# RMS normalisation with gamma, then projection by a 512×768 weight matrix

A Trainium2 kernel in Tile, and a series of changes to it. Each change is traced through the code, then its result is given.

The kernel flattens `x` to 16384 rows and treats them as 128 tiles of 128 rows, two tiles per turn of the main loop. GpSimd casts rows to bfloat16. TensorE transposes most tiles through PSUM while VectorE turns the rest in 32×32 blocks, and TensorE multiplies them by a weight copy that already carries `gamma`. ScalarE squares and sums each row into `ssq`, `root` turns the sums into `rstd`, and `finish_tile` multiplies each PSUM accumulator by its `rstd` column into the `ot` ring, which SP stores. All instructions but a few closing ones go into one list with named cells for the memory they read and write. `Order.emit` derives from that list the waits and semaphore counts of every entry but the last store, which is issued after it under Tile, and every wait refers to an earlier entry.

## The reference

~~~python
import numpy as np
def setup_inputs():
    batch, seq, dim, out_dim = 16, 1024, 512, 768
    return {
        "x": np.random.randn(batch, seq, dim).astype(np.float32),
        "gamma": np.ones(dim, dtype=np.float32),
        "weight": np.random.randn(dim, out_dim).astype(np.float32) * 0.1,
        "eps": np.float32(1e-5),
    }
def reference(x: np.ndarray, gamma: np.ndarray, weight: np.ndarray,
              eps: float) -> np.ndarray:
    rms = np.sqrt(np.mean(x ** 2, axis=-1, keepdims=True) + eps)
    x_norm = x / rms * gamma
    return np.matmul(x_norm, weight).astype(np.float32)
import numpy as _np_drawn
_drawn = setup_inputs
def setup_inputs():
    _np_drawn.random.seed(186132697)
    return _drawn()
~~~

## The kernel

This version passes the check below.

~~~python
from contextlib import ExitStack
import concourse.bass as bass
import concourse.tile as tile
from concourse import bass_utils, mybir
from concourse._compat import with_exitstack
from concourse import _compat as _cc
_cc.warn_once_per_call_stack = lambda *a, **k: None
if hasattr(_cc, "log"):
    _cc.log.warn_once_per_call_stack = lambda *a, **k: None
F32 = mybir.dt.float32
BF16 = mybir.dt.bfloat16
AF = mybir.ActivationFunctionType
P = 128
WIDE = 512
class Order:
    def __init__(self, tc):
        self.tc, self.ops = tc, []
    def add(self, proc, engine, issue, reads=(), writes=()):
        self.ops.append((proc, engine, issue, list(reads), list(writes)))
    def transfer(self, engine, issue, reads=(), writes=()):
        self.add(None, engine, issue, reads, writes)
    def emit(self):
        nc = self.tc.nc
        streams = {id(e): n for n, e in enumerate((nc.tensor, nc.vector, nc.scalar, nc.gpsimd, nc.sync))}
        writer, readers = {}, {}
        known = [dict() for _ in streams]
        clocks, needs, place, slot_of, slots = [], [], [], {}, []
        count = [0] * len(streams)
        for n, (proc, engine, _, reads, writes) in enumerate(self.ops):
            at = streams[id(engine)]
            if proc is None:
                me, turn = ("transfer", n), 1
            else:
                count[at] += 1
                me, turn = at, count[at]
            written = {writer[cell] for cell in reads + writes if cell in writer}
            read = {d for cell in writes for d in readers.get(cell, ())}
            need = []
            for d in sorted(written | read, reverse=True):
                who, when = place[d]
                if who == me and (engine is nc.tensor or d not in written):
                    continue
                if known[at].get(who, 0) < when:
                    need.append(d)
                    for k, v in clocks[d].items():
                        known[at][k] = max(known[at].get(k, 0), v)
            if proc is None:
                free = [k for k, d in enumerate(slots) if known[at].get(("transfer", d), 0)]
                if free:
                    slots[free[0]] = n
                else:
                    slots.append(n)
                slot_of[n] = ("slot", slots.index(n))
            clock = dict(known[at])
            clock[me] = turn
            place.append((me, turn))
            clocks.append(clock)
            needs.append(need)
            for cell in reads:
                readers.setdefault(cell, []).append(n)
            for cell in writes:
                writer[cell], readers[cell] = n, []
        awaited = {d for need in needs for d in need}
        seen = {who for clock in known for who in clock}
        last = [n for n, (me, _) in enumerate(place) if me not in seen and not isinstance(me, int)]
        sems, marks, done = {}, {}, {}
        for n in range(len(self.ops)):
            me = slot_of.get(n, place[n][0])
            if n in slot_of or n in awaited:
                if me not in sems:
                    sems[me] = self.tc.alloc_semaphore(f"done{len(sems)}")
                done[me] = done.get(me, 0) + (16 if n in slot_of else 1)
                marks[n] = (sems[me], done[me])
        for n, (proc, engine, issue, _, _) in enumerate(self.ops[:-1]):
            for d in needs[n]:
                engine.wait_ge(*marks[d])
            ins = issue()
            if n in marks:
                ins.then_inc(marks[n][0], 16 if n in slot_of else 1)
        return [marks[n] for n in last if n < len(self.ops) - 1], self.ops[-1][2]
@with_exitstack
def kernel_body(
    ctx: ExitStack,
    tc: tile.TileContext,
    x: bass.AP,
    gamma: bass.AP,
    weight: bass.AP,
    eps: float,
    out: bass.AP,
):
    nc = tc.nc
    PE, DVE, ACT, POOL, SP = nc.tensor, nc.vector, nc.scalar, nc.gpsimd, nc.sync
    order = Order(tc)
    def run(engine, issue, reads=(), writes=()):
        order.add(1, engine, issue, reads, writes)
    x = x.flatten_outer_dims()
    out = out.flatten_outer_dims()
    N, D = x.shape
    _, O = out.shape
    K = D // P
    NT = N // P
    NP = NT // 2
    XG, OG = 16, 8
    FIRST, START, LEAD = 2 * XG, 4, 14
    XTS, OTS, JKS = 3, 4, 10
    def stretches(group, parts):
        first, size, i = {}, {}, 0
        for g in range(NT // group):
            for n in parts.get(g, [group]):
                for t in range(i, i + n):
                    first[t], size[t] = i, n
                i += n
        return first, size
    last = NT // OG - 1
    x_first, x_size = stretches(OG, {0: [4, 4]})
    o_first, o_size = stretches(OG, {0: [1, 1, 2, 4], last - 1: [4, 4], last: [4, 2, 2]})
    def rows(ap, i, n):
        base, t = (i - i % OG, OG) if OG <= i < XG else (x_first[i], x_size[i]) if i < OG else (i - i % XG, XG) if i < 2 * XG else (i - i % (2 * XG), 2 * XG)
        return ap[base * P:(base + t) * P, :].rearrange("(p t) d -> p t d", t=t)[:, i - base:i - base + n, :]
    def sb(name, shape, dtype):
        return nc.alloc_sbuf_tensor(name, shape, dtype).ap()
    w_bf = sb("w_bf", [P, K, O], BF16)
    eps_sb = sb("eps_sb", [P, 1], F32)
    ident_f = sb("ident_f", [P, P], F32)
    g_sb = sb("g_sb", [P, 2, 2], F32)
    xt = [sb(f"xt{n}", [P, XG, D], F32) for n in range(2)]
    xb = [sb(f"xb{n}", [P, 8, D], BF16) for n in range(2)]
    jk = [sb(f"jk{n}", [P, D], BF16) for n in range(JKS)]
    xT = [sb(f"xT{n}", [P, 2, 2, P, 2], BF16) for n in range(XTS)]
    xq = sb("xq", [P, 4, D], BF16)
    xTq = sb("xTq", [P, 4, 2, P, 2], BF16)
    ot = [sb(f"ot{n}", [P, OG, O], F32) for n in range(OTS)]
    ssq = sb("ssq", [P, NT], F32)
    rstd = sb("rstd", [P, NT], F32)
    w_f32 = ot[-1][:, :K, :]
    warm = ot[-1][:, K, :].bitcast(BF16)[:, :WIDE]
    g_row = ot[-1][:2, K + 1, :2 * P].rearrange("h (w c) -> h w c", c=2)
    opening = [("w_f", k) for k in range(K)] + ["warm", "g_row"]
    psum = nc.alloc_psum_tensor("ps", [P, 8 * WIDE], F32).ap()
    ops = [psum[:, 2 * WIDE * n:2 * WIDE * (n + 1)] for n in range(3)]
    tp = [psum[:, WIDE * n:WIDE * (n + 1)].rearrange("p (t h m) -> p t h m", t=2, h=2) for n in (6, 7)]
    def cells(name, slot, i, n=1):
        return [(name, slot, t) for t in range(i, i + n)]
    def x_of(i, n=1):
        return xt[i // XG % 2][:, i % XG:i % XG + n, :], cells("x", i // XG % 2, i % XG, n)
    def load(i):
        dst, to = x_of(i, x_size[i])
        queue = SP if i < FIRST else ACT
        order.transfer(queue, lambda: queue.dma_start(out=dst, in_=rows(x, i, x_size[i])), writes=to)
    starts = [i for i in range(NT) if x_first[i] == i]
    def load_until(i):
        while starts and starts[0] < i:
            load(starts.pop(0))
    def cast(i, n=1):
        src, of = x_of(i, n)
        s = i // 8 % 2
        run(POOL, lambda: POOL.tensor_copy(out=xb[s][:, i % 8:i % 8 + n, :], in_=src), of, cells("xb", s, i % 8, n))
    squares = [0]
    def square(i):
        src, of = x_of(i)
        n = squares[0] % JKS
        squares[0] += 1
        run(ACT, lambda: ACT.activation(out=jk[n], in_=src[:, 0, :], func=AF.Square, accum_out=ssq[:, i:i + 1]),
            of, [("jk", n), ("ssq", i)])
    def root(i, n):
        s = slice(i, i + n)
        run(ACT, lambda: ACT.activation(out=ssq[:, s], in_=ssq[:, s], func=AF.Sqrt, scale=1.0 / D, bias=eps_sb),
            [("ssq", t) for t in range(i, i + n)] + ["eps"], [("rms", i)])
        run(DVE, lambda: DVE.reciprocal(out=rstd[:, s], in_=ssq[:, s]), [("rms", i)],
            [("rstd", t) for t in range(i, i + n)])
    def norms(i, n):
        for t in range(n):
            square(i + t)
        root(i, n)
    NORM_GROUPS = [(5, 2), (7, 4)] + [(f, 4) for f in range(11, NP - 5, 4)] + [(NP - 5, 5)]
    norm_end = {f + s - 1: (2 * f, 2 * s) for f, s in NORM_GROUPS}
    norm_turns = {3: [5], 4: [6], 5: [7, 8], 6: [9, 10], **{j: [j + 4] for j in range(7, NP - 6)}, NP - 6: [NP - 2, NP - 1]}
    def norms_of_group(j):
        square(2 * j)
        square(2 * j + 1)
        if j in norm_end:
            root(*norm_end[j])
    def bank(j, t):
        return (j + t) % 2 if j < 3 else j % 2
    def transpose_word(j, t, h):
        s, b = j // 4 % 2, bank(j, t)
        words = xb[s].rearrange("p a d -> p (a d)").bitcast(F32)
        lo = (j % 4 * 2 + t) * (D // 2) + h * P
        run(PE, lambda: PE.transpose(out=tp[b][:, t, h, :], in_=words[:, lo:lo + P], identity=ident_f),
            cells("xb", s, j % 4 * 2 + t) + ["ident"], [("tp", b)])
    xT_of = {}
    def evac(j, t=0, n=2):
        b = bank(j, t)
        src = tp[b].rearrange("p t h m -> p t (h m)").bitcast(BF16)
        dst = xT[j % XTS].rearrange("p t h m c -> p t (h m c)")
        run(DVE, lambda: DVE.tensor_copy(out=dst[:, t:t + n, :], in_=src[:, t:t + n, :]),
            [("tp", b)], cells("xT", j % XTS, t, n))
        for a in range(t, t + n):
            xT_of[2 * j + a] = (xT[j % XTS][:, a], [("xT", j % XTS, a)])
    def transpose_tile(i):
        for h in range(2):
            transpose_word(i // 2, i % 2, h)
        evac(i // 2, i % 2, 1)
    B = 32
    quad_moves = []
    def quad_of(j):
        return j // 2 if (2 * j) % XG >= XG - 4 and 2 * j >= XG else None
    def cast_quad(q):
        src, of = x_of(4 * q, 4)
        run(POOL, lambda: POOL.tensor_copy(out=xq, in_=src), of, ["xq"])
        for t in range(4):
            xT_of[4 * q + t] = (xTq[:, t], [("xTq", n) for n in range((P // B) ** 2)])
        words = xq.rearrange("p t d -> p (t d)").bitcast(F32).rearrange("p (a w) -> p a w", w=P)
        turned = xTq.rearrange("p t h m c -> p (t h m c)").bitcast(F32).rearrange("p (a m) -> p a m", m=P)
        for tokens in range(0, P, B):
            for features in range(0, P, B):
                quad_moves.append((turned[features:features + B, :, tokens:tokens + B],
                                   words[tokens:tokens + B, :, features:features + B], len(quad_moves)))
    def move(dst, src, n):
        run(DVE, lambda: DVE.transpose(out=dst, in_=src), ["xq"], [("xTq", n)])
    def move_quad(n):
        for _ in range(min(n, len(quad_moves))):
            move(*quad_moves.pop(0))
    def scale(engine, dst, src, r, reads, writes):
        if engine is ACT:
            run(ACT, lambda: ACT.mul(out=dst, in_=src, mul=r), reads, writes)
        else:
            run(DVE, lambda: DVE.tensor_single_scalar(out=dst, in_=src, scalar=r, op=mybir.AluOpType.mult), reads, writes)
    turns = iter(range(NT + 1))
    def accumulator():
        return next(turns) % 3
    def store(i):
        first, n = o_first[i], o_size[i]
        s = first // OG % OTS
        if i == first + n - 1:
            src = ot[s][:, first % OG:first % OG + n, :]
            order.transfer(SP, lambda: SP.dma_start(out=rows(out, first, n), in_=src), reads=cells("ot", s, first % OG, n))
    def hold(lhsT, of):
        run(PE, lambda: PE.ldweights(lhsT), of)
    def product(dst, lhsT, rhs, start, stop, reads, writes):
        run(PE, lambda: PE.add_instruction(mybir.InstMatmult(
            name=nc.get_next_instruction_name(), engine=mybir.EngineType.PE,
            ins=[PE.lower_ap(rhs), PE.lower_ap(lhsT)], outs=[PE.lower_ap(dst)],
            start_tensor_calc=start, stop_tensor_calc=stop, tile_size=(P, P), tile_position=(0, 0), ldweights=False)),
            reads, writes)
    def matmuls(i, a, ks, feed=None):
        block, of = xT_of[i]
        for k in ks:
            lhsT = block[:, k // 2, :, k % 2]
            hold(lhsT, of)
            for half, lo, hi in ((0, 0, WIDE), (1, WIDE, O)):
                product(ops[a][:, lo:hi], lhsT, w_bf[:, k, lo:hi], k == 0, k == K - 1,
                        of + [("w", k, half)], [("ops", a, half)])
            if feed:
                feed()
    def finish_tile(i, a, engine):
        s = i // OG % OTS
        before = [("ot", s, i % OG - 1)] if i == o_first[i] + o_size[i] - 1 else []
        scale(engine, ot[s][:, i % OG, :], ops[a][:, :O], rstd[:, i:i + 1],
              [("ops", a, 0), ("ops", a, 1), ("rstd", i)] + before, [("ot", s, i % OG)] + (opening if i == OG * (OTS - 1) else []))
        store(i)
    def feeder(pairs, gaps, alone=False):
        queue = [(j, t, h) for j in pairs for t in range(2) for h in range(2)]
        calls = iter(gaps)
        def feed():
            for _ in range(next(calls)):
                j, t, h = queue.pop(0)
                transpose_word(j, t, h)
                if alone and h == 1:
                    evac(j, t, 1)
                elif (t, h) == (1, 1):
                    evac(j)
        return feed
    order.transfer(ACT, lambda: ACT.dma_start(out=g_row, in_=gamma.rearrange("(h w c) -> h w c", w=P, c=2)), writes=["g_row"])
    run(ACT, lambda: ACT.preload_act_table(AF.Sqrt))
    wv = weight.rearrange("(h w c) o -> w h (c o)", w=P, c=2)
    def load_weights(h):
        order.transfer(SP, lambda: SP.dma_start(out=w_f32[:, 2 * h:2 * h + 2, :].rearrange("p c o -> p (c o)"), in_=wv[:, h, :]),
                       writes=[("w_f", 2 * h), ("w_f", 2 * h + 1)])
    load_until(4)
    load_weights(0)
    load_weights(1)
    load_until(FIRST)
    run(DVE, lambda: DVE.memset(warm, 0.0), [], ["warm"])
    run(DVE, lambda: DVE.memset(eps_sb, float(eps)), [], ["eps"])
    run(POOL, lambda: POOL.memset(ident_f, 0.0), [], ["ident"])
    run(POOL, lambda: POOL.affine_select(out=ident_f, in_=ident_f, compare_op=mybir.AluOpType.not_equal, fill=1.0, base=0,
                                         pattern=[[-1, P]], channel_multiplier=1), ["ident"], ["ident"])
    spare = accumulator()
    def warm_up(n):
        hold(warm[:, :P], ["warm"])
        for _ in range(n):
            product(ops[spare][:, :WIDE], warm[:, :P], warm, True, True, ["warm"], [("ops", spare, 0)])
    def weights(k, engine, lo=0, hi=O):
        halves = [half for half in range(2) if lo <= half * WIDE < hi]
        scale(engine, w_bf[:, k, lo:hi], w_f32[:, k, lo:hi], g_sb[:, k % 2, k // 2:k // 2 + 1],
              [("w_f", k), "g"], [("w", k, half) for half in halves])
    def turn_gamma(c):
        run(PE, lambda: PE.transpose(out=tp[0][:, 0, 0, 2 * c:2 * c + 2], in_=g_row[:, :, c], identity=ident_f[:2, :2]),
            ["g_row", "ident"], [("tp", 0)])
    warm_up(6)
    for c in range(2):
        turn_gamma(c)
    run(DVE, lambda: DVE.tensor_copy(out=g_sb.rearrange("p c h -> p (c h)"), in_=tp[0][:, 0, 0, :4]), [("tp", 0)], ["g"])
    cast(0)
    cast(1)
    cast(2, 2)
    norms(0, 2)
    warm_up(2)
    transpose_tile(0)
    transpose_tile(1)
    warm_up(2)
    weights(0, DVE, 0, WIDE)
    weights(0, DVE, WIDE, O)
    weights(1, ACT)
    acc = [accumulator() for _ in range(2)]
    for i in range(2):
        matmuls(i, acc[i], [0, 1])
    weights(2, DVE)
    weights(3, ACT)
    norms(2, 2)
    cast(4, 2)
    matmuls(0, acc[0], [2, 3])
    finish_tile(0, acc[0], ACT)
    matmuls(1, acc[1], [2, 3], feeder([1], [2, 2], alone=True))
    finish_tile(1, acc[1], DVE)
    cast(6, 2)
    mid, one, two, both = ([0, 0, 1, 1, 0, 1, 1, 0], [1, 1, 0, 1, 1, 0, 0, 0], [1, 0, 1, 0, 1, 0, 1, 0],
                           [1, 1, 1, 1, 1, 1, 1, 1])
    for j in range(1, NP):
        if j in (1, 2):
            cast(4 * j + 4, 4)
        elif j % 8 == 4 and j + 4 < NP:
            cast(2 * j + 8, 8)
        elif j % 8 == 6 and j + 2 < NP:
            cast(2 * j + 12, 4)
        if (2 * j + 2) % XG == 0 and 2 * j + 2 < NT:
            cast_quad((2 * j + 2 + XG - 4) // 4)
        elif 2 * j >= XG:
            move_quad(3)
        if j < 4:
            norms(2 * j + 2, 2)
        for pair in norm_turns.get(j, []):
            norms_of_group(pair)
        if j == START or j > START and (j + LEAD) % 4 == 0:
            load_until(2 * XG + OG if j == START else 2 * (j + LEAD) + OG)
        if j < 3:
            feed = feeder([j + 1], mid if j == 1 else one, alone=j == 1)
        elif j == 3:
            feed = feeder([4, 5], both)
        elif j + 2 < NP and quad_of(j + 2) is None:
            feed = feeder([j + 2], two)
        else:
            feed = None
        for i, engine in ((2 * j, ACT), (2 * j + 1, DVE)):
            a = accumulator()
            matmuls(i, a, range(K), feed)
            finish_tile(i, a, engine)
    with tc.tile_critical():
        left, last_store = order.emit()
    with tc.tile_critical() as others:
        for sem, count in left:
            ACT.wait_ge(sem, count)
    behind = SP.nop().ins
    ordered = mybir.DependencyInfo(mybir.DependencyClass.NoSync, mybir.DependencyReason.SCHED_ONLY)
    tc.add_manual_dep(behind, others.name, ordered)
    ins = last_store().ins
    tc.add_manual_dep(ins, behind.name, ordered)
    tc.declare_no_dep(ins, others, reason="ScalarE only waits for the stores ahead of the last")
_INS = ['x', 'gamma', 'weight', 'eps']
_OUTS = [((16, 1024, 768), 'float32')]
_NUMBERS = {'eps': 9.999999747378752e-06}
def kernel(**inputs):
    import numpy as _np
    import concourse.bacc as _bacc
    import concourse.tile as _tile
    from concourse import mybir as _mybir
    from concourse.bass_utils import run_bass_kernel_spmd as _run
    nc = _bacc.Bacc("TRN2", target_bir_lowering=False, num_devices=1)
    arrays, args = {}, []
    for name in _INS:
        if name in _NUMBERS:
            args.append(_NUMBERS[name])
            continue
        a = _np.ascontiguousarray(inputs[name])
        if a.dtype.kind in "iu":
            a = a.astype(_np.int64)
        arrays[f"in_{name}_dram"] = a
        args.append(nc.dram_tensor(f"in_{name}_dram", a.shape, _mybir.dt.from_np(a.dtype), kind="ExternalInput").ap())
    for i, (shape, dtype) in enumerate(_OUTS):
        dt = _mybir.dt.from_np(_np.dtype(dtype))
        args.append(nc.dram_tensor(f"out_{i}_dram", shape, dt, kind="ExternalOutput").ap())
    with _tile.TileContext(nc) as tc:
        kernel_body(tc, *args)
    r = _run(nc, [arrays], core_ids=[0])
    got = tuple(r.results[0][f"out_{i}_dram"] for i in range(len(_OUTS)))
    return got[0]
~~~

## The check

Each version is built for the chip and then run in the instruction-level simulator with its race detector on. The run must end, and the outputs must be finite and agree with the reference within bounds. A version can fail by a data race (a PSUM bank conflict among them), a semaphore race, a deadlock, NaN or inf, wrong values, a read of memory that it has not written, or a refusal by the build. The simulator fills memory that was never written with NaN and refuses most reads of bytes that still belong to an earlier tile. Tile gives a tile its slot at its first write; tiles of one tag take their slots in the order in which the code first writes them, while other ready work may be reordered; a deadlock over slots is found when the kernel is built.

## Change 1, to the kernel above

~~~diff
--- before.py
+++ after.py
@@ -272,7 +272,7 @@
                     evac(j)
         return feed
     order.transfer(ACT, lambda: ACT.dma_start(out=g_row, in_=gamma.rearrange("(h w c) -> h w c", w=P, c=2)), writes=["g_row"])
-    run(ACT, lambda: ACT.preload_act_table(AF.Sqrt))
+    run(ACT, lambda: ACT.preload_act_table(AF.Square))
     wv = weight.rearrange("(h w c) o -> w h (c o)", w=P, c=2)
     def load_weights(h):
         order.transfer(SP, lambda: SP.dma_start(out=w_f32[:, 2 * h:2 * h + 2, :].rearrange("p c o -> p (c o)"), in_=wv[:, h, :]),
~~~

The activation table that ScalarE preloads at the start is requested for `AF.Square` instead of `AF.Sqrt`. Two things are to be checked: whether every `AF.Sqrt` activation in `root` runs with a table set that holds its function, and whether the waits and semaphore counts that `Order.emit` derives for ScalarE stay matched to the instructions issued.

ScalarE runs `AF.Square` in `square`, `AF.Sqrt` in `root`, and `ACT.mul` in `scale`. The preload is an early request for a table set; no activation takes the set as an operand. The Trainium skill's page "ScalarE: Activation LUTs" states that a pass of the compiler back end puts a load before every activation that needs one, at about 2.7 µs for a switch of sets. The first `root(0, 2)` therefore runs with the square-root function in the active set whether or not the opening asked for it. The argument moves time only.

In the list the line stays one `run(ACT, ...)` entry at the same position, after the `g_row` transfer. `emit` gives it turn 1 on ScalarE whatever its function. It names no cells, so it enters no `need`, is never in `awaited`, has no entry in `marks` and adds no increment. Every later ScalarE entry keeps its turn, its waits and its semaphore value, so waits and counts still match.

Verdict: it passes the check.

Result: the version passed the check.

## Change 2, on top of change 1

~~~diff
--- before.py
+++ after.py
@@ -160,7 +160,7 @@
         src, of = x_of(i)
         n = squares[0] % JKS
         squares[0] += 1
-        run(ACT, lambda: ACT.activation(out=jk[n], in_=src[:, 0, :], func=AF.Square, accum_out=ssq[:, i:i + 1]),
+        run(ACT, lambda: ACT.activation(out=jk[n], in_=src[:, 0, :], func=AF.Square, scale=float(D) ** -0.5, accum_out=ssq[:, i:i + 1]),
             of, [("jk", n), ("ssq", i)])
     def root(i, n):
         s = slice(i, i + n)
~~~

The `AF.Square` activation in `square` now takes `scale=float(D) ** -0.5`, so its input is multiplied by that factor before squaring and accumulation into `ssq`. Two things are to be checked: whether the division by `D` is applied exactly once between `square` and `root`, and whether `eps_sb` is added to a value on the scale of the reference's mean.

`square` now accumulates the sum over 512 elements of (x · 512^-0.5)², because an activation applies its scale before the function. Each `ssq` column therefore already holds the mean of x². `root` still runs `AF.Sqrt` with `scale=1.0 / D`, so its argument is mean/512 + eps where the reference has mean + eps. The division by `D` is applied twice.

`eps_sb` is added after that second factor. With `x` drawn from a standard normal the mean is near 1, and the argument is about 0.001953 + 0.00001 instead of 1 + 0.00001. Relative to the mean, `eps` weighs 512 times too much; this second error is half a percent of the argument and is dwarfed by the first.

The root is about 0.0443, so `DVE.reciprocal` writes about 22.6 into `rstd` where about 1 belongs. `finish_tile` multiplies every accumulator by its `rstd` column, so all 16384 output rows come out about 22.6 times too large.

Verdict: it gives wrong values.

Result: the version gave wrong values.

~~~text
output 0 (16, 1024, 768): relative error 2.157e+01 (under 2e-2 is asked for); farthest at (0, 992, 341): -278.6341247558594 for -12.338499069213867
~~~

## Change 3, to the kernel above

This one passes the check and is taken as given; a later change starts from it.

~~~diff
--- before.py
+++ after.py
@@ -119,23 +119,23 @@
         return ap[base * P:(base + t) * P, :].rearrange("(p t) d -> p t d", t=t)[:, i - base:i - base + n, :]
     def sb(name, shape, dtype):
         return nc.alloc_sbuf_tensor(name, shape, dtype).ap()
+    g_row = sb("g_row", [2, P, 2], F32)
+    w_f32 = sb("w_f", [P, K, O], F32)
     w_bf = sb("w_bf", [P, K, O], BF16)
+    warm = sb("warm", [P, WIDE], BF16)
     eps_sb = sb("eps_sb", [P, 1], F32)
     ident_f = sb("ident_f", [P, P], F32)
     g_sb = sb("g_sb", [P, 2, 2], F32)
     xt = [sb(f"xt{n}", [P, XG, D], F32) for n in range(2)]
     xb = [sb(f"xb{n}", [P, 8, D], BF16) for n in range(2)]
-    jk = [sb(f"jk{n}", [P, D], BF16) for n in range(JKS)]
-    xT = [sb(f"xT{n}", [P, 2, 2, P, 2], BF16) for n in range(XTS)]
-    xq = sb("xq", [P, 4, D], BF16)
-    xTq = sb("xTq", [P, 4, 2, P, 2], BF16)
-    ot = [sb(f"ot{n}", [P, OG, O], F32) for n in range(OTS)]
+    jk = [sb(f"jk{n}", [P, D], BF16) for n in range(2)]
+    xT = [sb(f"xT{n}", [P, 2, 2, P, 2], BF16) for n in range(4)]
+    xq = [sb(f"xq{n}", [P, 4, D], BF16) for n in range(2)]
+    xTq = [sb(f"xTq{n}", [P, 4, 2, P, 2], BF16) for n in range(2)]
+    ot = [sb(f"ot{n}", [P, OG, O], F32) for n in range(3)]
     ssq = sb("ssq", [P, NT], F32)
+    rms = sb("rms", [P, NT], F32)
     rstd = sb("rstd", [P, NT], F32)
-    w_f32 = ot[-1][:, :K, :]
-    warm = ot[-1][:, K, :].bitcast(BF16)[:, :WIDE]
-    g_row = ot[-1][:2, K + 1, :2 * P].rearrange("h (w c) -> h w c", c=2)
-    opening = [("w_f", k) for k in range(K)] + ["warm", "g_row"]
     psum = nc.alloc_psum_tensor("ps", [P, 8 * WIDE], F32).ap()
     ops = [psum[:, 2 * WIDE * n:2 * WIDE * (n + 1)] for n in range(3)]
     tp = [psum[:, WIDE * n:WIDE * (n + 1)].rearrange("p (t h m) -> p t h m", t=2, h=2) for n in (6, 7)]
@@ -155,18 +155,27 @@
         src, of = x_of(i, n)
         s = i // 8 % 2
         run(POOL, lambda: POOL.tensor_copy(out=xb[s][:, i % 8:i % 8 + n, :], in_=src), of, cells("xb", s, i % 8, n))
+    SPARE = 2 * K * O // D
+    spares = w_f32.rearrange("p k o -> p (k o)").bitcast(BF16).rearrange("p (n d) -> p n d", d=D)
     squares = [0]
     def square(i):
         src, of = x_of(i)
-        n = squares[0] % JKS
+        n = squares[0]
         squares[0] += 1
-        run(ACT, lambda: ACT.activation(out=jk[n], in_=src[:, 0, :], func=AF.Square, accum_out=ssq[:, i:i + 1]),
-            of, [("jk", n), ("ssq", i)])
+        if n < 4:
+            to, dst = [("jk", n % 2)], jk[n % 2]
+        else:
+            n = (n - 4) % SPARE
+            to, dst = [("spare", n)], spares[:, n, :]
+            if squares[0] <= 4 + SPARE:
+                to.append(("w_f", n * K // SPARE))
+        run(ACT, lambda: ACT.activation(out=dst, in_=src[:, 0, :], func=AF.Square, accum_out=ssq[:, i:i + 1]),
+            of, to + [("ssq", i)])
     def root(i, n):
         s = slice(i, i + n)
-        run(ACT, lambda: ACT.activation(out=ssq[:, s], in_=ssq[:, s], func=AF.Sqrt, scale=1.0 / D, bias=eps_sb),
+        run(ACT, lambda: ACT.activation(out=rms[:, s], in_=ssq[:, s], func=AF.Sqrt, scale=1.0 / D, bias=eps_sb),
             [("ssq", t) for t in range(i, i + n)] + ["eps"], [("rms", i)])
-        run(DVE, lambda: DVE.reciprocal(out=rstd[:, s], in_=ssq[:, s]), [("rms", i)],
+        run(DVE, lambda: DVE.reciprocal(out=rstd[:, s], in_=rms[:, s]), [("rms", i)],
             [("rstd", t) for t in range(i, i + n)])
     def norms(i, n):
         for t in range(n):
@@ -192,11 +201,11 @@
     def evac(j, t=0, n=2):
         b = bank(j, t)
         src = tp[b].rearrange("p t h m -> p t (h m)").bitcast(BF16)
-        dst = xT[j % XTS].rearrange("p t h m c -> p t (h m c)")
+        dst = xT[j % 4].rearrange("p t h m c -> p t (h m c)")
         run(DVE, lambda: DVE.tensor_copy(out=dst[:, t:t + n, :], in_=src[:, t:t + n, :]),
-            [("tp", b)], cells("xT", j % XTS, t, n))
+            [("tp", b)], cells("xT", j % 4, t, n))
         for a in range(t, t + n):
-            xT_of[2 * j + a] = (xT[j % XTS][:, a], [("xT", j % XTS, a)])
+            xT_of[2 * j + a] = (xT[j % 4][:, a], [("xT", j % 4, a)])
     def transpose_tile(i):
         for h in range(2):
             transpose_word(i // 2, i % 2, h)
@@ -207,17 +216,18 @@
         return j // 2 if (2 * j) % XG >= XG - 4 and 2 * j >= XG else None
     def cast_quad(q):
         src, of = x_of(4 * q, 4)
-        run(POOL, lambda: POOL.tensor_copy(out=xq, in_=src), of, ["xq"])
+        s = 4 * q // XG % 2
+        run(POOL, lambda: POOL.tensor_copy(out=xq[s], in_=src), of, [("xq", s)])
         for t in range(4):
-            xT_of[4 * q + t] = (xTq[:, t], [("xTq", n) for n in range((P // B) ** 2)])
-        words = xq.rearrange("p t d -> p (t d)").bitcast(F32).rearrange("p (a w) -> p a w", w=P)
-        turned = xTq.rearrange("p t h m c -> p (t h m c)").bitcast(F32).rearrange("p (a m) -> p a m", m=P)
+            xT_of[4 * q + t] = (xTq[s][:, t], [("xTq", s, n) for n in range((P // B) ** 2)])
+        words = xq[s].rearrange("p t d -> p (t d)").bitcast(F32).rearrange("p (a w) -> p a w", w=P)
+        turned = xTq[s].rearrange("p t h m c -> p (t h m c)").bitcast(F32).rearrange("p (a m) -> p a m", m=P)
         for tokens in range(0, P, B):
             for features in range(0, P, B):
                 quad_moves.append((turned[features:features + B, :, tokens:tokens + B],
-                                   words[tokens:tokens + B, :, features:features + B], len(quad_moves)))
-    def move(dst, src, n):
-        run(DVE, lambda: DVE.transpose(out=dst, in_=src), ["xq"], [("xTq", n)])
+                                   words[tokens:tokens + B, :, features:features + B], s, len(quad_moves)))
+    def move(dst, src, s, n):
+        run(DVE, lambda: DVE.transpose(out=dst, in_=src), [("xq", s)], [("xTq", s, n)])
     def move_quad(n):
         for _ in range(min(n, len(quad_moves))):
             move(*quad_moves.pop(0))
@@ -231,7 +241,7 @@
         return next(turns) % 3
     def store(i):
         first, n = o_first[i], o_size[i]
-        s = first // OG % OTS
+        s = first // OG % 3
         if i == first + n - 1:
             src = ot[s][:, first % OG:first % OG + n, :]
             order.transfer(SP, lambda: SP.dma_start(out=rows(out, first, n), in_=src), reads=cells("ot", s, first % OG, n))
@@ -254,10 +264,10 @@
             if feed:
                 feed()
     def finish_tile(i, a, engine):
-        s = i // OG % OTS
+        s = i // OG % 3
         before = [("ot", s, i % OG - 1)] if i == o_first[i] + o_size[i] - 1 else []
         scale(engine, ot[s][:, i % OG, :], ops[a][:, :O], rstd[:, i:i + 1],
-              [("ops", a, 0), ("ops", a, 1), ("rstd", i)] + before, [("ot", s, i % OG)] + (opening if i == OG * (OTS - 1) else []))
+              [("ops", a, 0), ("ops", a, 1), ("rstd", i)] + before, [("ot", s, i % OG)])
         store(i)
     def feeder(pairs, gaps, alone=False):
         queue = [(j, t, h) for j in pairs for t in range(2) for h in range(2)]
~~~

## Change 4, on top of change 3

This one passes the check and is taken as given; a later change starts from it.

~~~diff
--- before.py
+++ after.py
@@ -102,7 +102,6 @@
     NP = NT // 2
     XG, OG = 16, 8
     FIRST, START, LEAD = 2 * XG, 4, 14
-    XTS, OTS, JKS = 3, 4, 10
     def stretches(group, parts):
         first, size, i = {}, {}, 0
         for g in range(NT // group):
~~~

## Change 5, to the kernel above

~~~diff
--- before.py
+++ after.py
@@ -102,7 +102,7 @@
     NP = NT // 2
     XG, OG = 16, 8
     FIRST, START, LEAD = 2 * XG, 4, 14
-    XTS, OTS, JKS = 3, 4, 10
+    XTS, OTS = 3, 4
     def stretches(group, parts):
         first, size, i = {}, {}, 0
         for g in range(NT // group):
@@ -125,10 +125,10 @@
     g_sb = sb("g_sb", [P, 2, 2], F32)
     xt = [sb(f"xt{n}", [P, XG, D], F32) for n in range(2)]
     xb = [sb(f"xb{n}", [P, 8, D], BF16) for n in range(2)]
-    jk = [sb(f"jk{n}", [P, D], BF16) for n in range(JKS)]
+    jk = [sb(f"jk{n}", [P, D], BF16) for n in range(2)]
     xT = [sb(f"xT{n}", [P, 2, 2, P, 2], BF16) for n in range(XTS)]
-    xq = sb("xq", [P, 4, D], BF16)
-    xTq = sb("xTq", [P, 4, 2, P, 2], BF16)
+    xq = [sb(f"xq{n}", [P, 4, D], BF16) for n in range(2)]
+    xTq = [sb(f"xTq{n}", [P, 4, 2, P, 2], BF16) for n in range(2)]
     ot = [sb(f"ot{n}", [P, OG, O], F32) for n in range(OTS)]
     ssq = sb("ssq", [P, NT], F32)
     rstd = sb("rstd", [P, NT], F32)
@@ -158,7 +158,7 @@
     squares = [0]
     def square(i):
         src, of = x_of(i)
-        n = squares[0] % JKS
+        n = squares[0] % 2
         squares[0] += 1
         run(ACT, lambda: ACT.activation(out=jk[n], in_=src[:, 0, :], func=AF.Square, accum_out=ssq[:, i:i + 1]),
             of, [("jk", n), ("ssq", i)])
@@ -207,17 +207,18 @@
         return j // 2 if (2 * j) % XG >= XG - 4 and 2 * j >= XG else None
     def cast_quad(q):
         src, of = x_of(4 * q, 4)
-        run(POOL, lambda: POOL.tensor_copy(out=xq, in_=src), of, ["xq"])
+        s = 4 * q // XG % 2
+        run(POOL, lambda: POOL.tensor_copy(out=xq[s], in_=src), of, [("xq", s)])
         for t in range(4):
-            xT_of[4 * q + t] = (xTq[:, t], [("xTq", n) for n in range((P // B) ** 2)])
-        words = xq.rearrange("p t d -> p (t d)").bitcast(F32).rearrange("p (a w) -> p a w", w=P)
-        turned = xTq.rearrange("p t h m c -> p (t h m c)").bitcast(F32).rearrange("p (a m) -> p a m", m=P)
+            xT_of[4 * q + t] = (xTq[s][:, t], [("xTq", s, n) for n in range((P // B) ** 2)])
+        words = xq[s].rearrange("p t d -> p (t d)").bitcast(F32).rearrange("p (a w) -> p a w", w=P)
+        turned = xTq[s].rearrange("p t h m c -> p (t h m c)").bitcast(F32).rearrange("p (a m) -> p a m", m=P)
         for tokens in range(0, P, B):
             for features in range(0, P, B):
                 quad_moves.append((turned[features:features + B, :, tokens:tokens + B],
-                                   words[tokens:tokens + B, :, features:features + B], len(quad_moves)))
-    def move(dst, src, n):
-        run(DVE, lambda: DVE.transpose(out=dst, in_=src), ["xq"], [("xTq", n)])
+                                   words[tokens:tokens + B, :, features:features + B], s, len(quad_moves)))
+    def move(dst, src, s, n):
+        run(DVE, lambda: DVE.transpose(out=dst, in_=src), [("xq", s)], [("xTq", s, n)])
     def move_quad(n):
         for _ in range(min(n, len(quad_moves))):
             move(*quad_moves.pop(0))
~~~

The `jk` ring shrinks from ten buffers to two, while `xq` and `xTq` become pairs selected by `s` in `cast_quad`, with `s` added to their cells. Two things are to be checked: whether every write and read of `xq` and `xTq` names the cell of the copy it touches, and whether the resulting allocations fit in an SBUF partition.

In `cast_quad`, `s = 4 * q // XG % 2` is fixed for the call. The GpSimd copy writes `xq[s]` under `("xq", s)`. The sixteen `quad_moves` entries carry the same `s`, and their views are cut from `xq[s]` and `xTq[s]`; `move` reads `("xq", s)` and writes `("xTq", s, n)`. `xT_of` gives `matmuls` the block `xTq[s][:, t]` with all sixteen cells of that copy. The index n runs 0 to 15 on every call, since seven turns of `move_quad(3)` lie between two calls and 21 exceeds 16. Every access names the copy it touches.

Dropping eight `jk` buffers frees 8 × 1024 bytes, and the second `xq` and second `xTq` take 4096 each. The total stays 212500 bytes, below the about 208 KiB left of 224 KiB after the 16 KiB descriptor scratch. With two `jk` buffers, a square rewrites `("jk", n)` from two squares earlier; that writer is in `written`, so `emit` makes ScalarE wait for it unless it is already known.

Verdict: it passes the check.

Result: the version passed the check.

## Change 6, to the kernel above

~~~diff
--- before.py
+++ after.py
@@ -119,7 +119,10 @@
         return ap[base * P:(base + t) * P, :].rearrange("(p t) d -> p t d", t=t)[:, i - base:i - base + n, :]
     def sb(name, shape, dtype):
         return nc.alloc_sbuf_tensor(name, shape, dtype).ap()
+    g_row = sb("g_row", [2, P, 2], F32)
+    w_f32 = sb("w_f", [P, K, O], F32)
     w_bf = sb("w_bf", [P, K, O], BF16)
+    warm = sb("warm", [P, WIDE], BF16)
     eps_sb = sb("eps_sb", [P, 1], F32)
     ident_f = sb("ident_f", [P, P], F32)
     g_sb = sb("g_sb", [P, 2, 2], F32)
~~~

Three SBUF allocations, bound to `g_row`, `w_f32` and `warm`, are added ahead of `eps_sb`, with the later assignments to those names kept. Two things are to be checked: whether all allocations together fit in an SBUF partition, and whether the buffers that the names finally denote are those that the `opening` cells protect against the first write to `ot[-1]`.

`sb` allocates at each call and nothing is given back. The three added lines take 1024 bytes for `g_row`, which reserves its bytes on every partition although it has two rows, 12288 for `w_f` and 1024 for `warm`. Beside them stand `w_bf` 6144, `eps_sb`, `ident_f` and `g_sb` 532, `xt` 65536, `xb` 16384, ten `jk` 10240, three `xT` 6144, `xq` 4096 and `xTq` 4096. That is 127508 bytes before the first `ot`. Each `ot` is 8·768·4 = 24576 bytes, so three of them bring the sum to 201236.

A partition has 224 KiB, of which 16 KiB is descriptor scratch, leaving about 208 KiB. The fourth `ot` finds fewer than 12 KiB and needs 24 KiB, so the list that builds `ot` cannot be completed.

The later lines such as `w_f32 = ot[-1][:, :K, :]` would rebind all three names to views that the `opening` cells protect, and the new tensors would stay unused. Those lines stand after the `ot` list and are never reached.

Verdict: the build refuses it.

Result: the version was refused by the build.

~~~text
AssertionError: ran out of SBUF while allocating tensor ot3 (dt.float32[128, 8, 768]); need 24576B, have 11552B (base=217792, top=229344)
  line 397, in kernel: kernel_body(tc, *args)
  line 135, in kernel_body: ot = [sb(f"ot{n}", [P, OG, O], F32) for n in range(OTS)]
  line 121, in sb: return nc.alloc_sbuf_tensor(name, shape, dtype).ap()
~~~

## Change 7, on top of change 5

~~~diff
--- before.py
+++ after.py
@@ -45,7 +45,7 @@
                     for k, v in clocks[d].items():
                         known[at][k] = max(known[at].get(k, 0), v)
             if proc is None:
-                free = [k for k, d in enumerate(slots) if known[at].get(("transfer", d), 0)]
+                free = [k for k, d in enumerate(slots) if known[at].get(("transfer", d), 0) and engine is not nc.gpsimd]
                 if free:
                     slots[free[0]] = n
                 else:
@@ -120,6 +120,7 @@
     def sb(name, shape, dtype):
         return nc.alloc_sbuf_tensor(name, shape, dtype).ap()
     w_bf = sb("w_bf", [P, K, O], BF16)
+    turn = sb("turn", [8, 1], F32)
     eps_sb = sb("eps_sb", [P, 1], F32)
     ident_f = sb("ident_f", [P, P], F32)
     g_sb = sb("g_sb", [P, 2, 2], F32)
@@ -230,12 +231,17 @@
     turns = iter(range(NT + 1))
     def accumulator():
         return next(turns) % 3
+    DIVIDED = (104,)
+    PARTS = [(POOL, slice(4, 16)), (SP, slice(16, P)), (SP, slice(0, 4))]
     def store(i):
         first, n = o_first[i], o_size[i]
         s = first // OG % OTS
         if i == first + n - 1:
-            src = ot[s][:, first % OG:first % OG + n, :]
-            order.transfer(SP, lambda: SP.dma_start(out=rows(out, first, n), in_=src), reads=cells("ot", s, first % OG, n))
+            src, dst = ot[s][:, first % OG:first % OG + n, :], rows(out, first, n)
+            for queue, part in PARTS if first in DIVIDED else [(SP, slice(0, P))]:
+                store_rows(queue, dst[part], src[part], cells("ot", s, first % OG, n))
+    def store_rows(queue, dst, src, of):
+        order.transfer(queue, lambda: queue.dma_start(out=dst, in_=src), reads=of)
     def hold(lhsT, of):
         run(PE, lambda: PE.ldweights(lhsT), of)
     def product(dst, lhsT, rhs, start, stop, reads, writes):
@@ -287,6 +293,7 @@
     run(POOL, lambda: POOL.memset(ident_f, 0.0), [], ["ident"])
     run(POOL, lambda: POOL.affine_select(out=ident_f, in_=ident_f, compare_op=mybir.AluOpType.not_equal, fill=1.0, base=0,
                                          pattern=[[-1, P]], channel_multiplier=1), ["ident"], ["ident"])
+    order.transfer(POOL, lambda: POOL.dma_start(out=turn, in_=gamma[:8].rearrange("(p a) -> p a", a=1)), writes=["turn"])
     spare = accumulator()
     def warm_up(n):
         hold(warm[:, :P], ["warm"])
~~~

The store at tile 104 is divided by partition among `POOL` and `SP` transfers, a small `POOL` load into `turn` is added, and GpSimd transfers always take new slots. Two things are to be checked: whether the three parts cover all partitions and each waits for its `ot` cells, and whether every added transfer has a sound semaphore and is awaited before the kernel ends.

Tile 104 starts an output group of eight, so `store` fires at tile 111 with `first` 104 and `s` 1. `PARTS` covers partitions 4–15, 16–127 and 0–3: 12 + 112 + 4 = 128, without overlap, and `dst` and `src` are cut by the same slice. Each transfer reads `cells("ot", 1, 0, 8)`, so `emit` finds the eight scaling writes in `written` and makes POOL or SP wait before the issue. Groups 14 and 15 use copies 2 and 3, so nothing rewrites these bytes.

The GpSimd transfers are the `turn` load and the 12-partition store. Each appends its own slot, whose semaphore receives 16. No later entry depends on them, so they enter no `known` clock and their slots are never taken over. SP reuses a slot only when its earlier transfer is known complete to SP. All four added transfers are missing from `seen`, and the final entry is the store of tiles 126 and 127, so `left` holds them and ScalarE waits. `turn` brings the SBUF sum to 212504 of about 212800 bytes.

Verdict: it passes the check.

Result: the version passed the check.

## Change 8, on top of change 7

~~~diff
--- before.py
+++ after.py
@@ -120,7 +120,7 @@
     def sb(name, shape, dtype):
         return nc.alloc_sbuf_tensor(name, shape, dtype).ap()
     w_bf = sb("w_bf", [P, K, O], BF16)
-    turn = sb("turn", [8, 1], F32)
+    turn = sb("turn", [12, 2], F32)
     eps_sb = sb("eps_sb", [P, 1], F32)
     ident_f = sb("ident_f", [P, P], F32)
     g_sb = sb("g_sb", [P, 2, 2], F32)
@@ -240,6 +240,8 @@
             src, dst = ot[s][:, first % OG:first % OG + n, :], rows(out, first, n)
             for queue, part in PARTS if first in DIVIDED else [(SP, slice(0, P))]:
                 store_rows(queue, dst[part], src[part], cells("ot", s, first % OG, n))
+            if first in DIVIDED:
+                turn_engines(12)
     def store_rows(queue, dst, src, of):
         order.transfer(queue, lambda: queue.dma_start(out=dst, in_=src), reads=of)
     def hold(lhsT, of):
@@ -293,7 +295,9 @@
     run(POOL, lambda: POOL.memset(ident_f, 0.0), [], ["ident"])
     run(POOL, lambda: POOL.affine_select(out=ident_f, in_=ident_f, compare_op=mybir.AluOpType.not_equal, fill=1.0, base=0,
                                          pattern=[[-1, P]], channel_multiplier=1), ["ident"], ["ident"])
-    order.transfer(POOL, lambda: POOL.dma_start(out=turn, in_=gamma[:8].rearrange("(p a) -> p a", a=1)), writes=["turn"])
+    def turn_engines(n):
+        order.transfer(POOL, lambda: POOL.dma_start(out=turn[:n, n // 12:n // 12 + 1], in_=gamma[:n].rearrange("(p a) -> p a", a=1)), writes=[("turn", n)])
+    turn_engines(8)
     spare = accumulator()
     def warm_up(n):
         hold(warm[:, :P], ["warm"])
~~~

The `turn` load becomes a function `turn_engines`, called with 8 at the opening and with 12 after the divided store, and `turn` grows to `[12, 2]`. Two things are to be checked: whether the two transfers write disjoint bytes of `turn`, as their separate cells imply, and whether `turn_engines` is bound before `store` first calls it.

`turn_engines(8)` writes `turn[:8, 0:1]`, because 8 // 12 is 0, and `turn_engines(12)` writes `turn[:12, 1:2]`, because 12 // 12 is 1. In a partition the first is bytes 0–3 and the second bytes 4–7. The cells `("turn", 8)` and `("turn", 12)` give `emit` no edge between the two transfers, and none is needed since they share no byte. Both only read `gamma`, and nothing reads `turn`.

`turn_engines` is a local of `kernel_body`, bound just before `turn_engines(8)` in the opening. `store` looks the name up when it is called. Its first call comes from `finish_tile(0, acc[0], ACT)`, further down, and the call with 12 happens at tile 111, when `first` is 104. The name is bound by then.

Both loads append slots of their own with a count of 16, no clock learns of them, and the list still ends with the store of tiles 126 and 127. They stand in `left`, where ScalarE awaits them.

Verdict: it passes the check.

Result: the version passed the check.

## Change 9, on top of change 7

~~~diff
--- before.py
+++ after.py
@@ -102,7 +102,7 @@
     NP = NT // 2
     XG, OG = 16, 8
     FIRST, START, LEAD = 2 * XG, 4, 14
-    XTS, OTS = 3, 4
+    XTS, OTS, JKS = 3, 4, 10
     def stretches(group, parts):
         first, size, i = {}, {}, 0
         for g in range(NT // group):
@@ -120,7 +120,7 @@
     def sb(name, shape, dtype):
         return nc.alloc_sbuf_tensor(name, shape, dtype).ap()
     w_bf = sb("w_bf", [P, K, O], BF16)
-    turn = sb("turn", [8, 1], F32)
+    turn = sb("turn", [12, 2], F32)
     eps_sb = sb("eps_sb", [P, 1], F32)
     ident_f = sb("ident_f", [P, P], F32)
     g_sb = sb("g_sb", [P, 2, 2], F32)
@@ -240,6 +240,8 @@
             src, dst = ot[s][:, first % OG:first % OG + n, :], rows(out, first, n)
             for queue, part in PARTS if first in DIVIDED else [(SP, slice(0, P))]:
                 store_rows(queue, dst[part], src[part], cells("ot", s, first % OG, n))
+            if first in DIVIDED:
+                turn_engines(12)
     def store_rows(queue, dst, src, of):
         order.transfer(queue, lambda: queue.dma_start(out=dst, in_=src), reads=of)
     def hold(lhsT, of):
@@ -293,7 +295,9 @@
     run(POOL, lambda: POOL.memset(ident_f, 0.0), [], ["ident"])
     run(POOL, lambda: POOL.affine_select(out=ident_f, in_=ident_f, compare_op=mybir.AluOpType.not_equal, fill=1.0, base=0,
                                          pattern=[[-1, P]], channel_multiplier=1), ["ident"], ["ident"])
-    order.transfer(POOL, lambda: POOL.dma_start(out=turn, in_=gamma[:8].rearrange("(p a) -> p a", a=1)), writes=["turn"])
+    def turn_engines(n):
+        order.transfer(POOL, lambda: POOL.dma_start(out=turn[:n, n // 12:n // 12 + 1], in_=gamma[:n].rearrange("(p a) -> p a", a=1)), writes=[("turn", n)])
+    turn_engines(8)
     spare = accumulator()
     def warm_up(n):
         hold(warm[:, :P], ["warm"])
~~~

`JKS` is defined as 10, `turn` grows to `[12, 2]`, and `turn_engines` loads it with 8 elements at the opening and 12 after the divided store. Two things are to be checked: whether the two `turn_engines` transfers touch disjoint bytes, as their separate cells imply, and whether the index in `square` stays within the allocated `jk` buffers.

The column index in `turn_engines` is `n // 12`: 0 for 8 and 1 for 12. The opening load fills bytes 0–3 of partitions 0–7, and the load after the divided store fills bytes 4–7 of partitions 0–11. The separate cells `("turn", 8)` and `("turn", 12)` leave the two unordered, and no byte is common, so no order is required. Each GpSimd transfer appends its own slot and semaphore with one count of 16. Neither is in `seen` and neither is the last entry, so ScalarE waits for both through `left`. The function is bound before `turn_engines(8)`, long before `store` reaches tile 111.

`square` in the version it starts from computes `n = squares[0] % 2`, and `jk` is built with `range(2)`. No expression reads `JKS`, so its value 10 cannot move the index beyond 1. `XTS` and `OTS` stay 3 and 4. The wider `turn` takes 8 bytes per partition, and the sum is 212508 of about 212800 usable bytes.

Verdict: it passes the check.

Result: the version passed the check.

## Change 10, on top of change 7

~~~diff
--- before.py
+++ after.py
@@ -120,7 +120,7 @@
     def sb(name, shape, dtype):
         return nc.alloc_sbuf_tensor(name, shape, dtype).ap()
     w_bf = sb("w_bf", [P, K, O], BF16)
-    turn = sb("turn", [8, 1], F32)
+    turn = sb("turn", [12, 1], F32)
     eps_sb = sb("eps_sb", [P, 1], F32)
     ident_f = sb("ident_f", [P, P], F32)
     g_sb = sb("g_sb", [P, 2, 2], F32)
@@ -240,6 +240,8 @@
             src, dst = ot[s][:, first % OG:first % OG + n, :], rows(out, first, n)
             for queue, part in PARTS if first in DIVIDED else [(SP, slice(0, P))]:
                 store_rows(queue, dst[part], src[part], cells("ot", s, first % OG, n))
+            if first in DIVIDED:
+                turn_engines(12)
     def store_rows(queue, dst, src, of):
         order.transfer(queue, lambda: queue.dma_start(out=dst, in_=src), reads=of)
     def hold(lhsT, of):
@@ -293,7 +295,9 @@
     run(POOL, lambda: POOL.memset(ident_f, 0.0), [], ["ident"])
     run(POOL, lambda: POOL.affine_select(out=ident_f, in_=ident_f, compare_op=mybir.AluOpType.not_equal, fill=1.0, base=0,
                                          pattern=[[-1, P]], channel_multiplier=1), ["ident"], ["ident"])
-    order.transfer(POOL, lambda: POOL.dma_start(out=turn, in_=gamma[:8].rearrange("(p a) -> p a", a=1)), writes=["turn"])
+    def turn_engines(n):
+        order.transfer(POOL, lambda: POOL.dma_start(out=turn[:n], in_=gamma[:n].rearrange("(p a) -> p a", a=1)), writes=[("turn", n)])
+    turn_engines(8)
     spare = accumulator()
     def warm_up(n):
         hold(warm[:, :P], ["warm"])
~~~

`turn` grows to `[12, 1]`, and `turn_engines` loads `turn[:n]` with `n` of 8 at the opening and 12 after the divided store. Two things are to be checked: whether the two transfers into `turn` are ordered wherever their bytes overlap, given the cells `("turn", n)`, and whether both transfers are awaited before the kernel ends.

`turn_engines(8)` writes `turn[:8]` and `turn_engines(12)` writes `turn[:12]`, both one column of four bytes, so partitions 0–7 are written by both. The cells are `("turn", 8)` and `("turn", 12)`, two different keys in `writer`. When `emit` reaches the second load, `written` is empty, and so is `need`. Nothing else reads either cell, so POOL's `known` never holds the first transfer, and POOL issues the second without waiting on the first one's semaphore.

Both go through the GpSimd queue. The Trainium skill's page "DMA: Bandwidth & Descriptors" states that two DMAs on the same engine and queue are not ordered in their writes; only the completion semaphore orders them. The second write of `turn` is therefore unsynchronised with the first. A chip would take no harm, since both loads put the same `gamma` values into the shared bytes and nothing reads `turn`; it is the race detector's rule that is broken.

The end holds: both transfers are missing from `seen`, so `left` has ScalarE wait for each.

Verdict: it fails with a data race.

Result: the version failed with a data race.

~~~text
RaceCondition: Single-core race (core 0)
WRITE(turn) without proper synchronization with prior op WRITE(turn) that updates done10 to 16, but this WRITE only waited on done10 >= 0. Both are SDMA packets (numbered per (queue, engine) ring, over the whole run, in the order their producers registered them): prior is packets on SWDGE queue 0 (qPoolDynamic) engines 0,1,2,3,4,5,6,7 (#0 on engine 0); current is packets on SWDGE queue 0 (qPoolDynamic) engines 0,1,2,3,4,5,6,7,8,9,10,11 (#2 on engine 0): same ring (engine 0), but no packet from #0 up to (not including) #2 carries DMB or WB, and a bit on the later packet itself orders nothing be [cut]
[cut]
~~~

## Change 11, on top of change 4

~~~diff
--- before.py
+++ after.py
@@ -127,10 +127,12 @@
     g_sb = sb("g_sb", [P, 2, 2], F32)
     xt = [sb(f"xt{n}", [P, XG, D], F32) for n in range(2)]
     xb = [sb(f"xb{n}", [P, 8, D], BF16) for n in range(2)]
-    jk = [sb(f"jk{n}", [P, D], BF16) for n in range(2)]
+    JK = 6
+    jk = [sb(f"jk{n}", [P, D], BF16) for n in range(JK)]
     xT = [sb(f"xT{n}", [P, 2, 2, P, 2], BF16) for n in range(4)]
-    xq = [sb(f"xq{n}", [P, 4, D], BF16) for n in range(2)]
-    xTq = [sb(f"xTq{n}", [P, 4, 2, P, 2], BF16) for n in range(2)]
+    room = w_f32.rearrange("p k o -> p (k o)").bitcast(BF16)
+    xq = [sb("xq", [P, OG, D], BF16), room[:, OG * D:OG * D + 4 * D].rearrange("p (t d) -> p t d", d=D)]
+    xTq = [sb("xTq", [P, OG, 2, P, 2], BF16), room[:, :OG * D].rearrange("p (t h m c) -> p t h m c", h=2, m=P, c=2)]
     ot = [sb(f"ot{n}", [P, OG, O], F32) for n in range(3)]
     ssq = sb("ssq", [P, NT], F32)
     rms = sb("rms", [P, NT], F32)
@@ -154,22 +156,13 @@
         src, of = x_of(i, n)
         s = i // 8 % 2
         run(POOL, lambda: POOL.tensor_copy(out=xb[s][:, i % 8:i % 8 + n, :], in_=src), of, cells("xb", s, i % 8, n))
-    SPARE = 2 * K * O // D
-    spares = w_f32.rearrange("p k o -> p (k o)").bitcast(BF16).rearrange("p (n d) -> p n d", d=D)
     squares = [0]
     def square(i):
         src, of = x_of(i)
-        n = squares[0]
+        n = squares[0] % JK
         squares[0] += 1
-        if n < 4:
-            to, dst = [("jk", n % 2)], jk[n % 2]
-        else:
-            n = (n - 4) % SPARE
-            to, dst = [("spare", n)], spares[:, n, :]
-            if squares[0] <= 4 + SPARE:
-                to.append(("w_f", n * K // SPARE))
-        run(ACT, lambda: ACT.activation(out=dst, in_=src[:, 0, :], func=AF.Square, accum_out=ssq[:, i:i + 1]),
-            of, to + [("ssq", i)])
+        run(ACT, lambda: ACT.activation(out=jk[n], in_=src[:, 0, :], func=AF.Square, accum_out=ssq[:, i:i + 1]),
+            of, [("jk", n), ("ssq", i)])
     def root(i, n):
         s = slice(i, i + n)
         run(ACT, lambda: ACT.activation(out=rms[:, s], in_=ssq[:, s], func=AF.Sqrt, scale=1.0 / D, bias=eps_sb),
@@ -210,26 +203,30 @@
             transpose_word(i // 2, i % 2, h)
         evac(i // 2, i % 2, 1)
     B = 32
-    quad_moves = []
-    def quad_of(j):
-        return j // 2 if (2 * j) % XG >= XG - 4 and 2 * j >= XG else None
-    def cast_quad(q):
-        src, of = x_of(4 * q, 4)
-        s = 4 * q // XG % 2
-        run(POOL, lambda: POOL.tensor_copy(out=xq[s], in_=src), of, [("xq", s)])
-        for t in range(4):
-            xT_of[4 * q + t] = (xTq[s][:, t], [("xTq", s, n) for n in range((P // B) ** 2)])
-        words = xq[s].rearrange("p t d -> p (t d)").bitcast(F32).rearrange("p (a w) -> p a w", w=P)
-        turned = xTq[s].rearrange("p t h m c -> p (t h m c)").bitcast(F32).rearrange("p (a m) -> p a m", m=P)
-        for tokens in range(0, P, B):
-            for features in range(0, P, B):
-                quad_moves.append((turned[features:features + B, :, tokens:tokens + B],
-                                   words[tokens:tokens + B, :, features:features + B], s, len(quad_moves)))
-    def move(dst, src, s, n):
-        run(DVE, lambda: DVE.transpose(out=dst, in_=src), [("xq", s)], [("xTq", s, n)])
-    def move_quad(n):
-        for _ in range(min(n, len(quad_moves))):
-            move(*quad_moves.pop(0))
+    moves = []
+    def turned_by_vector(j):
+        b, at = divmod(2 * j, XG)
+        return b == 1 and at >= XG - 4 or b > 1 and at >= XG - OG
+    def cast_block(b):
+        n = 4 if b == 1 else OG
+        i = XG * (b + 1) - n
+        src, of = x_of(i, n)
+        q, s = (1, 1) if b == 1 else (0, b % 2)
+        dead = [("w_f", k) for k in range(K)] if b == 1 else []
+        run(POOL, lambda: POOL.tensor_copy(out=xq[q], in_=src), of, [("xq", q)] + dead)
+        for t in range(n):
+            xT_of[i + t] = (xTq[s][:, t], [("xTq", s, m) for m in range((P // B) ** 2)])
+        words = xq[q].rearrange("p t d -> p (t d)").bitcast(F32).rearrange("p (a w) -> p a w", w=P)
+        turned = xTq[s][:, :n].rearrange("p t h m c -> p (t h m c)").bitcast(F32).rearrange("p (a m) -> p a m", m=P)
+        for m in range((P // B) ** 2):
+            tokens, features = B * (m // (P // B)), B * (m % (P // B))
+            moves.append((turned[features:features + B, :, tokens:tokens + B],
+                          words[tokens:tokens + B, :, features:features + B], q, s, m))
+    def move(dst, src, q, s, m):
+        run(DVE, lambda: DVE.transpose(out=dst, in_=src), [("xq", q)], [("xTq", s, m)])
+    def move_some(n):
+        for _ in range(min(n, len(moves))):
+            move(*moves.pop(0))
     def scale(engine, dst, src, r, reads, writes):
         if engine is ACT:
             run(ACT, lambda: ACT.mul(out=dst, in_=src, mul=r), reads, writes)
@@ -336,17 +333,24 @@
     cast(6, 2)
     mid, one, two, both = ([0, 0, 1, 1, 0, 1, 1, 0], [1, 1, 0, 1, 1, 0, 0, 0], [1, 0, 1, 0, 1, 0, 1, 0],
                            [1, 1, 1, 1, 1, 1, 1, 1])
+    MOVES = [3, 3, 2, 0, 0, 2, 3, 3]
     for j in range(1, NP):
         if j in (1, 2):
             cast(4 * j + 4, 4)
-        elif j % 8 == 4 and j + 4 < NP:
-            cast(2 * j + 8, 8)
-        elif j % 8 == 6 and j + 2 < NP:
-            cast(2 * j + 12, 4)
-        if (2 * j + 2) % XG == 0 and 2 * j + 2 < NT:
-            cast_quad((2 * j + 2 + XG - 4) // 4)
-        elif 2 * j >= XG:
-            move_quad(3)
+        elif j == 4:
+            cast(16, 8)
+        elif j == 6:
+            cast(24, 4)
+        elif j % 8 == 2 and j + 6 < NP:
+            cast(2 * j + 12, 8)
+        if j == 7:
+            cast_block(1)
+        elif j % 8 == 3 and 8 < j < NP - 8:
+            cast_block((j + 5) // 8)
+        if 8 <= j < 14:
+            move_some(3)
+        elif j >= 14:
+            move_some(MOVES[j % 8])
         if j < 4:
             norms(2 * j + 2, 2)
         for pair in norm_turns.get(j, []):
@@ -357,11 +361,11 @@
             feed = feeder([j + 1], mid if j == 1 else one, alone=j == 1)
         elif j == 3:
             feed = feeder([4, 5], both)
-        elif j + 2 < NP and quad_of(j + 2) is None:
+        elif j + 2 < NP and not turned_by_vector(j + 2):
             feed = feeder([j + 2], two)
         else:
             feed = None
-        for i, engine in ((2 * j, ACT), (2 * j + 1, DVE)):
+        for i, engine in ((2 * j, ACT), (2 * j + 1, ACT if j % 8 == 0 and j >= 2 * 8 else DVE)):
             a = accumulator()
             matmuls(i, a, range(K), feed)
             finish_tile(i, a, engine)
~~~

Vector-side transposes now cover eight tiles per block after the first, `w_f32` hosts `xq[1]` and `xTq[1]`, squares rotate through six `jk` buffers, and some tiles finish on ScalarE. Two things are to be checked: whether writes into `room` are ordered after the `weights` reads of `w_f32`, and whether each block's `moves` are all issued before its tiles reach `matmuls`.

`room` is `w_f32` as 6144 bfloat16 elements: `xTq[1]` takes 0–4095 and `xq[1]` takes 4096–6143. `cast_block(1)`, at `j` 7, is the first write there, and `dead` adds all four `("w_f", k)` cells to its writes. The five `weights` entries stand earlier and read those cells, so `emit` has GpSimd wait for VectorE and ScalarE unless it already knows of those reads. Block 1's moves read `("xq", 1)`, so VectorE's writes to `xTq[1]` follow that copy; later odd blocks use the same VectorE stream, and their cells wait for earlier `matmuls` reads.

Block 1 has 16 moves: three a turn from `j` 8 make 15 by 12, and the sixteenth goes at 13; its tiles start at `j` 14. Two block 2 moves also go at 13. `MOVES` then gives 3, 3, 3, 3, 2 for `j` 14–18, sixteen before `j` 20. Each later block is cast at `j % 8` 3 and moves 2+3+3+3+3+2 = 16 within seven turns; its tiles start two turns later. SBUF sums to 208916 of about 212800 bytes.

Verdict: it passes the check.

Result: the version passed the check.

## Change 12, on top of change 7

~~~diff
--- before.py
+++ after.py
@@ -120,7 +120,7 @@
     def sb(name, shape, dtype):
         return nc.alloc_sbuf_tensor(name, shape, dtype).ap()
     w_bf = sb("w_bf", [P, K, O], BF16)
-    turn = sb("turn", [8, 1], F32)
+    turn = sb("turn", [12, 2], F32)
     eps_sb = sb("eps_sb", [P, 1], F32)
     ident_f = sb("ident_f", [P, P], F32)
     g_sb = sb("g_sb", [P, 2, 2], F32)
@@ -217,9 +217,9 @@
         for tokens in range(0, P, B):
             for features in range(0, P, B):
                 quad_moves.append((turned[features:features + B, :, tokens:tokens + B],
-                                   words[tokens:tokens + B, :, features:features + B], s, len(quad_moves)))
-    def move(dst, src, s, n):
-        run(DVE, lambda: DVE.transpose(out=dst, in_=src), [("xq", s)], [("xTq", s, n)])
+                                   words[tokens:tokens + B, :, features:features + B], len(quad_moves)))
+    def move(dst, src, n):
+        run(DVE, lambda: DVE.transpose(out=dst, in_=src), ["xq"], [("xTq", n)])
     def move_quad(n):
         for _ in range(min(n, len(quad_moves))):
             move(*quad_moves.pop(0))
@@ -240,6 +240,8 @@
             src, dst = ot[s][:, first % OG:first % OG + n, :], rows(out, first, n)
             for queue, part in PARTS if first in DIVIDED else [(SP, slice(0, P))]:
                 store_rows(queue, dst[part], src[part], cells("ot", s, first % OG, n))
+            if first in DIVIDED:
+                turn_engines(12)
     def store_rows(queue, dst, src, of):
         order.transfer(queue, lambda: queue.dma_start(out=dst, in_=src), reads=of)
     def hold(lhsT, of):
@@ -293,7 +295,9 @@
     run(POOL, lambda: POOL.memset(ident_f, 0.0), [], ["ident"])
     run(POOL, lambda: POOL.affine_select(out=ident_f, in_=ident_f, compare_op=mybir.AluOpType.not_equal, fill=1.0, base=0,
                                          pattern=[[-1, P]], channel_multiplier=1), ["ident"], ["ident"])
-    order.transfer(POOL, lambda: POOL.dma_start(out=turn, in_=gamma[:8].rearrange("(p a) -> p a", a=1)), writes=["turn"])
+    def turn_engines(n):
+        order.transfer(POOL, lambda: POOL.dma_start(out=turn[:n, n // 12:n // 12 + 1], in_=gamma[:n].rearrange("(p a) -> p a", a=1)), writes=[("turn", n)])
+    turn_engines(8)
     spare = accumulator()
     def warm_up(n):
         hold(warm[:, :P], ["warm"])
~~~

`turn` is widened and loaded twice through `turn_engines`, and `move` takes `(dst, src, n)` with cells `"xq"` and `("xTq", n)`. Two things are to be checked: whether the cells that `move` names are those that `cast_quad` writes and `matmuls` reads, and whether the two `turn_engines` transfers write disjoint bytes of `turn`.

`cast_quad` still copies into `xq[s]` under `("xq", s)`, and `xT_of` still gives `matmuls` the cells `("xTq", s, n)`. `move` reads `"xq"` and writes `("xTq", n)`, keys that no other entry uses. `writer` holds nothing for `"xq"`, so a move gets no wait on the GpSimd copy.

The first quad is cast at `j` 7 with q 7, so `s` is 1 and the buffer is `xq[1]`. At `j` 8 `move_quad(3)` issues VectorE transposes that read it. VectorE's knowledge of GpSimd comes through the evacuated TensorE transposes; the newest is pair 9, cast by `cast(16, 8)`. After that GpSimd still has `cast(24, 4)` and then the quad copy, so the read of `xq[1]` is unordered with its write, and a chip could turn stale bytes. The same mismatch leaves `matmuls` without a wait for the moves; its tiles come at `j` 14, so the transposes meet the fault first.

The two `turn_engines` loads use columns 0 and 1 of `turn`, bytes 0–3 and 4–7, and are disjoint.

Verdict: it fails with a data race.

Result: the version failed with a data race.

~~~text
RaceCondition: Single-core race (core 0)
READ(xq1) without proper synchronization with prior op WRITE(xq1) which is Pool instruction #18, but this READ is only synchronized with Pool instructions through #16.
Prior Instruction I-483 :  PL TensorCopy out=[dt.bfloat16@xq1_set:[[2048, 128], [1, 2048]]] in=[dt.float32@xt1_set+6144:[[8192, 128], [1, 2048]]]  update:S[done9]++1
Current Instruction I-527 : DVE StreamTranspose out=[dt.float32@xTq1_set:[[1024, 32], [128, 8], [1, 32]]] in=[dt.float32@xq1_set:[[1024, 32], [128, 8], [1, 32]]] 
~~~
